# A change to a kernel

A Trainium2 kernel in raw Bass. Each change is traced through the code before it is run; then its result is given, and at the end why.

## The inputs

From the reference program:

~~~python
D_MODEL = 1024
BATCH = 1
SEQ = 512
DEPTH = 2
MEM_LEN = 256
N_EVEN = (DEPTH + 1) // 2
N_ODD = DEPTH // 2
MIX_WIDTH = D_MODEL
EPS = 1e-6
Q_BLOCK = 128
HGRN_DIM = 128
HGRN_WIDTH = MIX_WIDTH // 2
HGRN_HEADS = HGRN_WIDTH // HGRN_DIM
HGRN_CHUNK = 64
DIFF_WIDTH = MIX_WIDTH - HGRN_WIDTH
DIFF_HEADS = 4
DIFF_V_DIM = DIFF_WIDTH // DIFF_HEADS
DIFF_QK_DIM = DIFF_V_DIM // 2
FOX_WIDTH = MIX_WIDTH // 2
FOX_HEADS = 8
FOX_DIM = FOX_WIDTH // FOX_HEADS
CONV_CH = MIX_WIDTH - FOX_WIDTH
CONV_WIDTH = 31
XATTN_HEADS = 4
XATTN_DIM = D_MODEL // XATTN_HEADS
D_FF = 2816
EVEN_IN = 4 * HGRN_WIDTH + 3 * DIFF_WIDTH
EVEN_SPLITS = [HGRN_WIDTH, 2 * HGRN_WIDTH, 3 * HGRN_WIDTH, 4 * HGRN_WIDTH,
               4 * HGRN_WIDTH + DIFF_WIDTH, 4 * HGRN_WIDTH + 2 * DIFF_WIDTH]
ODD_IN = 3 * FOX_WIDTH + FOX_HEADS + 2 * CONV_CH
ODD_SPLITS = [FOX_WIDTH, 2 * FOX_WIDTH, 3 * FOX_WIDTH, 3 * FOX_WIDTH + FOX_HEADS,
              3 * FOX_WIDTH + FOX_HEADS + CONV_CH]
~~~

The reference program's inputs, by name, type and shape:

~~~text
x: float32 [1, 512, 1024]
mem: float32 [1, 256, 1024]
ffn_norm_pre: float32 [2, 2, 1024]
ffn_norm_post: float32 [2, 2, 1024]
ffn_w_gate: float32 [2, 2, 1024, 2816]
ffn_w_up: float32 [2, 2, 1024, 2816]
ffn_w_down: float32 [2, 2, 2816, 1024]
mix_norm_pre: float32 [2, 1024]
mix_norm_post: float32 [2, 1024]
even_w_in: float32 [1, 1024, 3584]
even_w_out: float32 [1, 1024, 1024]
hgrn_lb_logits: float32 [1, 512]
hgrn_norm_g: float32 [1, 512]
diff_lambda: float32 [1, 4, 64]
diff_norm_g: float32 [1, 512]
odd_w_in: float32 [1, 1024, 2568]
odd_w_out: float32 [1, 1024, 1024]
fox_f_bias: float32 [1, 8]
conv_w: float32 [1, 31, 512]
conv_b: float32 [1, 512]
conv_ln_g: float32 [1, 512]
conv_ln_b: float32 [1, 512]
xattn_norm_pre: float32 [2, 1024]
xattn_norm_post: float32 [2, 1024]
mem_norm_g: float32 [2, 1024]
xattn_w_q: float32 [2, 1024, 1024]
xattn_w_kv: float32 [2, 1024, 2048]
xattn_w_o: float32 [2, 1024, 1024]
~~~

## The kernel

This version passes the check below. Parts that the changes do not touch are left out, as marked.

~~~python
import math
from collections import Counter
import numpy as np
import concourse.bass as bass
from concourse import mybir
D = 1024
SEQ = 512
MEM = 256
FF = 2816
DEPTH = 2
assert (DEPTH + 1) // 2 == 1
P = 128
KT = D // P
TT = SEQ // P
MT = MEM // P
EPS = 1e-6
GC = 512
PK = 2
RAW_SLOTS = 4
SPLIT_SLOTS = 4
LOOKAHEAD = 3
HEAD = 128
FOX_HEADS = 8
CONV_W = 31
CONV_T = 4
FF_PASSES = ((0, 6), (6, 5))
NEG = -1e30
FFN_PRE, FFN_POST, MIX_PRE, MIX_POST, X_PRE, X_POST = 0, 32, 64, 80, 96, 112
MEM_G, HGRN_G, DIFF_G, CONV_B, LN_G, LN_B, CONV_TAPS = 128, 144, 148, 152, 156, 160, 164
N_VEC = CONV_TAPS + CONV_W * CONV_T
def stages():
    out = []
    def ffn(l, j):
        for n, (g0, ng) in enumerate(FF_PASSES):
            out.append(("gate_up", l, (j, n), ng, KT // PK))
            out.append(("down", l, (j, n), 2, ng))
    for l in range(DEPTH):
        ffn(l, 0)
        out.append(("even_in", l, None, 7, 4) if l % 2 == 0 else ("odd_in", l, None, 6, 4))
        out.append(("mix_out", l, None, 2, 4))
        out.append(("kv", l, None, 4, 4))
        out.append(("xq", l, None, 2, 4))
        out.append(("xo", l, None, 2, 4))
        ffn(l, 1)
    return out
EVEN_COLS = [("a_f", 512), ("a_q", 0), ("a_g", 1536), ("a_i", 1024), ("b_q", 2048), ("b_k", 2560), ("b_v", 3072)]
ODD_COLS = [("d_a", 1544), ("d_g", 2056), ("c_f", 1536), ("c_q", 0), ("c_k", 512), ("c_v", 1024)]
TOKEN_MAJOR = ("a_i", "b_v", "c_v")
DIFF_STEPS = [(h, b) for h in range(4) for b in range(TT)]
FOX_STEPS = [(h, b) for h in range(4) for b in range(TT)]
X_STEPS = [(h, b) for h in range(2) for b in range(TT)]
LEVELS = [64, 32, 16, 8, 4, 2, 1]
CROSS = [(1, 0), (2, 1), (3, 2), (2, 0), (3, 1), (3, 0)]
def build(nc, A, out):
    f32, f32r, bf16, i8 = mybir.dt.float32, mybir.dt.float32r, mybir.dt.bfloat16, mybir.dt.int8
    ALU, ACT, AX = mybir.AluOpType, mybir.ActivationFunctionType, mybir.AxisListType
    MUL, ADD, SUB = ALU.mult, ALU.add, ALU.subtract
    LAM_INIT = 0.8 - 0.6 * math.exp(-0.3 * 0)
    FLOAT = 4
    top = [(int(nc.sbuf_base) + 511) // 512 * 512]
    def place(name, shape, dt=f32, at=None, size=FLOAT):
        n = (int(np.prod(shape[1:])) * size + 31) // 32 * 32
        if at is None:
            at = top[0]
            top[0] += n
        assert at + n <= nc.sbuf_usable_end, (name, at + n - nc.sbuf_usable_end)
        return nc.alloc_sbuf_tensor_at(name, shape, dt, offset=at)
    NB = 4 * SEQ
    h = place("h", [P, KT, SEQ])
    y_at = top[0]
    y = place("y", [P, KT, SEQ])
    x_at = top[0]
    xhi = place("xhi", [P, KT, SEQ], f32r)
    xlo = place("xlo", [P, KT, SEQ], f32r)
    raw = place("raw", [P, RAW_SLOTS, PK, GC])
    whi = place("whi", [P, SPLIT_SLOTS, PK, GC], f32r)
    wlo = place("wlo", [P, SPLIT_SLOTS, PK, GC], f32r)
    memT = place("memT", [P, KT, MEM])
    ring = place("ring", [P, 4, SEQ])
    rsb = place("rsb", [P, SEQ])
    diag = place("diag", [P, TT, P])
    ident = place("ident", [P, P])
    ones = place("ones", [P, P])
    vec = place("vec", [P, N_VEC])
    neg_half = place("neg_half", [P, 16])
    var = place("var", [P, 16])
    rstd = place("rstd", [P, 16])
    rstd_in = place("rstd_in", [P, TT])
# ... lines 89 to 97 left out
    level_mask = place("level_mask", [P, len(LEVELS) + 1, P], i8, size=1)
# ... lines 99 to 109 left out
    mid_hi = place("mid_hi", [P, 12, SEQ], f32r, at(0))
    mid_lo = place("mid_lo", [P, 12, SEQ], f32r, at(6144))
# ... lines 112 to 114 left out
    a_k = place("a_k", [P, 4, SEQ], f32, at(NB))
    a_q = place("a_q", [P, 4, SEQ], f32, at(2 * NB))
    a_g = place("a_g", [P, 4, SEQ], f32, at(3 * NB))
    a_v = place("a_v", [P, TT, SEQ], f32, at(4 * NB))
    b_q = place("b_q", [P, 4, SEQ], f32, at(5 * NB))
    b_k = place("b_k", [P, 4, SEQ], f32, at(6 * NB))
    b_v = place("b_v", [P, TT, SEQ], f32, at(7 * NB))
    alibi = place("alibi", [4, SEQ], f32r, at(8 * NB))
    soft = place("soft", [P, 4, SEQ], f32, y_at)
    logf = place("logf", [P, 4, SEQ], f32, y_at + NB * FLOAT)
    cross = place("cross", [P, 24, P], f32, y_at)
    lv = place("lv", [P, 2, 4 * SEQ], f32, x_at)
    scoresT = place("scoresT", [P, 16, P], f32, x_at + 2 * NB * FLOAT)
    kd2 = place("kd2", [P, 4, 2, P], f32, x_at + 3 * NB * FLOAT)
    kd3 = place("kd3", [P, 4, P], f32, x_at + (3 * NB + 1024) * FLOAT)
    probs = place("probs", [P, 2, 2, SEQ], f32, x_at)
    probsT = place("probsT", [P, 2 * TT, P], f32, x_at + NB * FLOAT)
    U0 = CONV_W - 1
    UN = CONV_T * (U0 + SEQ)
# ... lines 134 to 147 left out
    PS = nc.alloc_psum_tensor("ps", [P, 8, 512], f32)
    flat = lambda t: t.rearrange("p a b -> p (a b)")
    blocks_of = lambda b0, b1: PS[:, b0:b1, :].rearrange("p a (b j) -> p (a b) j", j=P)
    def sem(name):
        return nc.alloc_semaphore(name)
# ... lines 153 to 155 left out
    hi_made, lo_made, pieces_used = map(sem, ("hi_made", "lo_made", "pieces_used"))
# ... lines 157 to 163 left out
    h_squared, h_summed, ring_squared, ring_summed = map(sem, (
        "h_squared", "h_summed", "ring_squared", "ring_summed"))
    var_ready, rstd_ready, diag_ready, spread_ready, spread_used = map(sem, (
        "var_ready", "rstd_ready", "diag_ready", "spread_ready", "spread_used"))
    gate_scaled, up_scaled, gate_silu, product_ready, mid_hi_ready, mid_lo_ready = map(sem, (
        "gate_scaled", "up_scaled", "gate_silu", "product_ready", "mid_hi_ready", "mid_lo_ready"))
    y_ready, proj_ready, v_ready, y_mixed = map(sem, ("y_ready", "proj_ready", "v_ready", "y_mixed"))
    scores_ready, negmax_ready, exp_done, probs_ready = map(sem, (
        "scores_ready", "negmax_ready", "exp_done", "probs_ready"))
    probsT_ready, probsT_copied, o_ready, o_copied = map(sem, (
        "probsT_ready", "probsT_copied", "o_ready", "o_copied"))
    softplus_ready, level_diff, level_exp, level_ready, level_scores, level_merged = map(sem, (
        "softplus_ready", "level_diff", "level_exp", "level_ready", "level_scores", "level_merged"))
    decay_ready, cross_ready, cross_scores, cross_copied, cum_ready, cum_hi_ready, cum_lo_ready = map(sem, (
        "decay_ready", "cross_ready", "cross_scores", "cross_copied", "cum_ready", "cum_hi_ready", "cum_lo_ready"))
    sigmoid_ready, conv_ready, conv_summed, conv_centred, conv_scaled = map(sem, (
        "sigmoid_ready", "conv_ready", "conv_summed", "conv_centred", "conv_scaled"))
    y_silu = sem("y_silu")
    STAGES = stages()
    total_pieces = sum(ng * n for _, _, _, ng, n in STAGES) - 3 * (DEPTH // 2)
    def group_pieces(kind, g, n):
        return 1 if kind == "odd_in" and ODD_COLS[g][0] == "c_f" else n
    def straight_groups(ng):
        return 2 if ng % 2 == 0 else 1
    def column_name(kind, g):
        return {"even_in": EVEN_COLS, "odd_in": ODD_COLS}[kind][g][0] if kind in ("even_in", "odd_in") else ""
    def from_h(kind, arg):
        return kind in ("even_in", "odd_in", "xq") or (kind == "gate_up" and arg[1] == 0)
    def gain_of(kind, l, arg):
        return {"even_in": MIX_PRE, "odd_in": MIX_PRE, "xq": X_PRE}[kind] + l * KT if kind != "gate_up" else \
            FFN_PRE + (2 * l + arg[0]) * KT
    def ends_sublayer(kind, arg):
        return kind in ("mix_out", "xo") or (kind == "down" and arg[1] == 1)
    def post_gain(kind, l, arg):
        return {"mix_out": MIX_POST, "xo": X_POST}[kind] + l * KT if kind != "down" else \
            FFN_POST + (2 * l + arg[0]) * KT
    def diff_block(i):
        return i // TT, i % TT
    class Engine:
        def __init__(self, eng, chain):
            self.eng, self.chain = eng, chain
            self.made, self.seen, self.last = Counter(), Counter(), None
            self.piece = self.group = 0
        def run(self, ins, s=None, n=1):
            s = self.chain if s is None else s
            self.made[s.name] += n
            ins.then_inc(s, n)
            self.last = (s, self.made[s.name])
        def own(self):
            self.eng.wait_ge(*self.last)
        def await_(self, s, n=1):
            self.seen[s.name] += n
            self.eng.wait_ge(s, self.seen[s.name])
        def release_banks(self):
            self.eng.wait_ge(*self.last).then_inc(bank_free[self.group % 2], 1)
        def group_done(self):
            self.eng.wait_ge(pieces_used, self.piece + SPLIT_SLOTS)
# ... lines 221 to 244 left out
        def load(base, g, halves):
            slot = base % RAW_SLOTS
            sp.wait_ge(lo_made, base + 1 + 4 * g)
            for dst, src in halves(slot):
                sp.dma_start(dst, src).then_inc(raw_full[slot], 16)
        def two_rows(w, k0, c0):
            def halves(slot):
                for i in range(2):
                    yield raw[:, slot, i, :], w[(k0 + i) * P:(k0 + i + 1) * P, c0:c0 + GC]
            return halves
        def gate_and_up(l, j, kp, c0):
            def halves(slot):
                for i, name in enumerate(("ffn_w_gate", "ffn_w_up")):
                    w = A[name][l, j].rearrange("(k p) n -> p k n", p=P)
                    yield raw[:, slot, :, i * 256:(i + 1) * 256], w[:, 2 * kp:2 * kp + 2, bass.ds(c0, 256)]
            return halves
        def forget_rows(w, c0):
            def halves(slot):
                dst = raw[:, slot].rearrange("p a (b n) -> p (a b) n", n=P)
                src = w.rearrange("(k p) n -> p k n", p=P)
                for i in range(2):
                    yield dst[:, 4 * i:4 * i + 4, :], src[:, 4 * i:4 * i + 4, c0:c0 + P]
            return halves
        piece = 0
        for kind, l, arg, ng, np_ in STAGES:
# ... lines 270 to 306 left out
    def _(pool):
        E = Engine(pool, pool_step)
        g = nc.gpsimd
        def on_diagonal(t, pattern):
            E.run(g.memset(t, 0.0))
            E.own()
            E.run(g.affine_select(out=t, in_=t, compare_op=ALU.not_equal, fill=1.0, base=0,
                                  pattern=pattern, channel_multiplier=1))
# ... lines 315 to 330 left out
        E.run(g.affine_select(out=causal_neg[:], in_=causal_neg[:], compare_op=ALU.is_ge, fill=NEG, base=0,
                              pattern=[[-1, P]], channel_multiplier=1))
# ... lines 333 to 346 left out
        def power(n):
            E.await_(var_ready)
            E.run(g.tensor_tensor(rstd[:, 0:n], var[:, 0:n], neg_half[:, 0:n], ALU.pow), rstd_ready)
        power(MT)
        products = 0
        for kind, l, arg, ng, np_ in STAGES:
# ... lines 353 to 355 left out
                def multiply(n):
                    pool.wait_ge(gate_silu, n)
                    pool.wait_ge(up_scaled, n)
                    g.tensor_tensor(up[:], gate[:], up[:], MUL).then_inc(product_ready, 1)
# ... lines 360 to 374 left out
    def _(act):
        E = Engine(act, scalar_step)
        a = nc.scalar.activation
        def split(base, g=0):
            slot = base % RAW_SLOTS
            act.wait_ge(raw_full[slot], 32 * (base // RAW_SLOTS + 1) + 32 * g)
            act.wait_ge(pieces_used, base + 1 + 4 * g)
            a(flat(whi[:, slot]), flat(raw[:, slot]), ACT.Copy).then_inc(hi_made, 1)
        def split_next():
            if E.piece + LOOKAHEAD < total_pieces:
                split(E.piece + LOOKAHEAD)
            E.piece += 1
        def open_input(gain):
            for k in range(KT):
                E.await_(h_ready)
                E.run(a(xhi[:, k, :], h[:, k, :], ACT.Copy, scale=vec[:, gain + k:gain + k + 1]), xhi_ready)
            split(E.piece + LOOKAHEAD)
            for k in range(KT):
                E.run(a(y[:, k, :], h[:, k, :], ACT.Square), h_squared)
        def square_into_ring(src):
            n = E.made[ring_squared.name]
            if n >= 4:
                act.wait_ge(ring_summed, n - 3)
            E.run(a(ring[:, n % 4, :], src, ACT.Square), ring_squared)
        def input_from_y(ready=None):
            for k in range(KT):
                if ready is not None:
                    E.await_(ready)
                E.run(a(xhi[:, k, :], y[:, k, :], ACT.Copy), xhi_ready)
        def memory_input(l):
            for k in range(KT):
                E.run(a(m_hi[:, k, :], memT[:, k, :], ACT.Copy,
                        scale=vec[:, MEM_G + l * KT + k:MEM_G + l * KT + k + 1]), m_hi_ready)
# ... lines 408 to 440 left out
        for kind, l, arg, ng, np_ in STAGES:
# ... lines 442 to 452 left out
            if kind == "gate_up":
                def body(base, g, n, tile, skip_split=False):
                    for kp in range(4):
                        if not (skip_split and kp == 0):
                            split(base + kp + LOOKAHEAD, g)
                    act.wait_ge(gate_scaled, n)
                    a(gate[:], gate[:], ACT.Silu).then_inc(gate_silu, 1)
                    act.wait_ge(product_ready, n)
                    a(mid_hi[:, tile, :], up[:], ACT.Copy).then_inc(mid_hi_ready, 1)
                first = straight_groups(ng)
                for q in range(first):
# ... lines 464 to 468 left out
                mids += ng
                E.made[mid_hi_ready.name] = mids
                E.last = (mid_hi_ready, mids)
                E.piece += 4 * ng
                E.group += ng
                continue
            for g in range(ng):
                for kp in range(group_pieces(kind, g, np_)):
                    if early and g == 0 and kp == 0:
                        E.piece += 1
                    else:
                        split_next()
                bank = 4 * (E.group % 2)
                name = column_name(kind, g)
                if kind in ("mix_out", "xo", "down"):
                    if ends_sublayer(kind, arg):
                        for c in range(4):
                            E.await_(y_ready)
                            square_into_ring(y[:, 4 * g + c, :])
                    else:
# ... lines 489 to 499 left out
                else:
                    E.await_(proj_ready)
                    if name == "a_f":
                        E.run(a(a_k[:], a_b[:], ACT.Sigmoid, scale=-1.0))
# ... lines 504 to 516 left out
                        E.own()
                        E.run(a(c_z[:, 1, :], c_z[:, 1, :], ACT.Ln, bias=ones[0:FOX_HEADS, 0:1]), softplus_ready)
                        E.await_(cum_ready)
                        E.run(a(cum_hi[:], c_z[:, 0, :], ACT.Copy), cum_hi_ready)
                E.group += 1
            if kind == "even_in":
                for n in range(len(LEVELS)):
                    E.await_(level_diff)
                    E.run(a(lv[:, n % 2, :], lv[:, n % 2, :], ACT.Exp), level_exp)
                act.wait_ge(level_scores, len(LEVELS))
                E.run(a(lv[:, 0, :], flat(a_b[:]), ACT.Exp), decay_ready)
                E.run(a(tile_decay[:], a_b[:].rearrange("p h (t j) -> p h t j", j=P)[:, :, :, P - 1], ACT.Exp),
                      decay_ready)
                E.await_(level_diff)
                E.run(a(lv[:, 1, :], lv[:, 1, :], ACT.Exp), decay_ready)
                E.await_(cross_scores)
# ... lines 533 to 560 left out
    def _(dve):
        E = Engine(dve, vector_step)
        v = nc.vector
        def split(base, g=0):
            slot = base % RAW_SLOTS
            dve.wait_ge(hi_made, base + 1 + 4 * g)
            v.tensor_tensor(flat(wlo[:, slot]), flat(raw[:, slot]), flat(whi[:, slot]).bitcast(f32),
                            SUB).then_inc(lo_made, 1)
        def split_next():
            if E.piece + LOOKAHEAD < total_pieces:
                split(E.piece + LOOKAHEAD)
            E.piece += 1
        def make_diag(cols):
            E.run(v.tensor_tensor(diag[:], ident[:].unsqueeze(1).broadcast_to([P, TT, P]),
                                  cols.unsqueeze(2).broadcast_to([P, TT, P]), MUL), diag_ready)
        def variance(src, n, cols):
            E.run(v.tensor_scalar(var[:, 0:cols], src, 1.0 / n, EPS, MUL, ADD), var_ready)
        def input_stats(bank):
            E.await_(h_summed)
            variance(PS[:, bank, 0:TT], D, TT)
            E.await_(rstd_ready)
            E.run(v.tensor_copy(rstd_in[:], rstd[:, 0:TT]))
            make_diag(rstd[:, 0:TT])
        def input_spread(bank):
            E.await_(spread_ready)
            E.run(v.tensor_copy(rsb[:], PS[:, bank + 1, :]), spread_used)
            E.own()
        def input_lo(k, gain=None):
            E.await_(xhi_ready)
            if gain is None:
                E.run(v.tensor_tensor(xlo[:, k, :], y[:, k, :], xhi[:, k, :].bitcast(f32), SUB), xlo_ready)
            else:
                E.run(v.scalar_tensor_tensor(out=xlo[:, k, :], in0=h[:, k, :], scalar=vec[:, gain + k:gain + k + 1],
                                             in1=xhi[:, k, :].bitcast(f32), op0=MUL, op1=SUB), xlo_ready)
        def memory_lo(l):
            for k in range(KT):
                E.await_(m_hi_ready)
                c = MEM_G + l * KT + k
                E.run(v.scalar_tensor_tensor(out=m_lo[:, k, :], in0=memT[:, k, :], scalar=vec[:, c:c + 1],
                                             in1=m_hi[:, k, :].bitcast(f32), op0=MUL, op1=SUB), m_lo_ready)
# ... lines 601 to 617 left out
        def attention(n_steps, nk_of, scale, differential, meanwhile=None):
# ... lines 619 to 646 left out
        E.run(v.tensor_reduce(out=lam[:, 0:2], in_=lam_in[:, 0:4:2, :], axis=AX.X, op=ADD), lam_exp)
# ... lines 648 to 685 left out
        def convolve(n):
            for _ in range(n):
                next(conv_left, None)
# ... lines 689 to 693 left out
        for n_stage, (kind, l, arg, ng, np_) in enumerate(STAGES):
# ... lines 695 to 697 left out
            if kind == "gate_up":
                def body(base, g, n, tile, with_stats=False, bank=0):
# ... lines 700 to 707 left out
                    if started:
                        dve.wait_ge(product_ready, n - 1)
                    v.tensor_tensor(gate[:], PS[:, bank:bank + 2, :],
                                    rsb[:].unsqueeze(1).broadcast_to([P, 2, SEQ]), MUL).then_inc(gate_scaled, 1)
                    if started:
                        dve.wait_ge(mid_lo_ready, n - 1)
                    v.tensor_tensor(up[:], PS[:, bank + 2:bank + 4, :],
                                    rsb[:].unsqueeze(1).broadcast_to([P, 2, SEQ]), MUL).then_inc(up_scaled, 1)
                    dve.wait_ge(up_scaled, n).then_inc(bank_free[bank // 4], 1)
                    dve.wait_ge(mid_hi_ready, n)
                    v.tensor_tensor(mid_lo[:, tile, :], up[:], mid_hi[:, tile, :].bitcast(f32),
                                    SUB).then_inc(mid_lo_ready, 1)
# ... lines 720 to 731 left out
                continue
            if kind == "mix_out":
                memory_lo(l)
            first_bank = 4 * (E.group % 2)
            if kind == "odd_in":
                E.run(v.memset(u[:, :, 0:U0], 0.0))
            for g in range(ng):
                bank = 4 * (E.group % 2)
                name = column_name(kind, g)
                for kp in range(group_pieces(kind, g, np_)):
                    split_next()
                    if stats and g == 0 and kp == 0:
                        input_stats(other)
                    if kind == "odd_in" and g >= 3:
                        convolve(5)
                if stats and g == 0:
                    input_spread(other)
                if kind in ("down", "mix_out", "xo"):
                    E.group_done()
                    for c in range(4):
                        k = 4 * g + c
                        if kind == "down" and arg[1] == 1:
                            E.run(v.tensor_tensor(y[:, k, :], PS[:, bank + c, :], y[:, k, :], ADD), y_ready)
                        else:
                            E.run(v.tensor_copy(y[:, k, :], PS[:, bank + c, :]), y_ready)
                    E.release_banks()
                elif name in TOKEN_MAJOR or (kind == "kv" and g >= 2):
                    pass
# ... lines 760 to 795 left out
                    if name == "d_g":
                        E.await_(sigmoid_ready)
                        E.run(v.tensor_tensor(u[:, :, U0:], u[:, :, U0:], sg[:], MUL))
                        E.own()
                E.group += 1
            if kind == "even_in":
                E.group_done()
                E.run(v.memset(scoresT[:], 0.0))
                bflat = flat(a_b[:])
                def halves(t, L):
                    t = t.rearrange("p (b r j) -> p b r j", r=2, j=L)
                    return t[:, :, 0, :], t[:, :, 1, :]
                def level_sub(n):
                    L = LEVELS[n]
                    nb = 4 * SEQ // (2 * L)
                    left, right = halves(bflat, L)
                    ref = left[:, :, L - 1:L].broadcast_to([P, nb, L])
                    if n >= 2:
                        dve.wait_ge(level_scores, n - 1)
                    dl, dr = halves(lv[:, n % 2, :], L)
                    E.run(v.tensor_tensor(dl, ref, left, SUB))
                    E.run(v.tensor_tensor(dr, right, ref, SUB), level_diff)
                def level_mul(n):
                    L = LEVELS[n]
                    E.await_(level_exp)
                    dl, dr = halves(lv[:, n % 2, :], L)
                    kl, _ = halves(flat(a_k[:]), L)
                    _, qr = halves(flat(a_q[:]), L)
                    E.run(v.tensor_tensor(dl, dl, kl, MUL))
                    E.run(v.tensor_tensor(dr, dr, qr, MUL), level_ready)
                def level_merge(n):
                    E.await_(level_scores)
                    if n:
                        dve.wait_ge(level_merged, n)
                    E.run(v.copy_predicated(scoresT[:], level_mask[:, n, :].unsqueeze(1).broadcast_to([P, 16, P]),
                                            blocks_of(4 * (n % 2), 4 * (n % 2) + 4)), level_merged)
                n_levels = len(LEVELS)
                level_sub(0)
                for n in range(n_levels):
                    if n + 1 < n_levels:
                        level_sub(n + 1)
                    level_mul(n)
                    if n >= 1:
                        level_merge(n - 1)
                level_merge(n_levels - 1)
                level_merge(n_levels)
                b4 = a_b[:].rearrange("p h (t j) -> p (h t) j", j=P)
                E.run(v.tensor_tensor(lv[:, 1, :].rearrange("p (t j) -> p t j", j=P),
                                      b4[:, :, P - 1:P].broadcast_to([P, 16, P]), b4, SUB), level_diff)
                E.await_(decay_ready, 3)
                E.run(v.tensor_tensor(lv[:, 0, :], lv[:, 0, :], flat(a_q[:]), MUL))
                E.run(v.tensor_tensor(lv[:, 1, :], lv[:, 1, :], flat(a_k[:]), MUL))
                E.own()
# ... lines 849 to 906 left out
    def _(pe):
        E = Engine(pe, None)
        mm = nc.tensor.matmul
        def three(out_ap, lh, ll, rh, rl, start, stop):
            mm(out_ap, lh, rl, start=start, stop=False)
            mm(out_ap, ll, rh, start=False, stop=False)
            return mm(out_ap, lh, rh, start=False, stop=stop)
        def spread(bank):
            E.await_(diag_ready)
            for t in range(TT):
                last = mm(PS[:, bank, t * P:(t + 1) * P], ones[:], diag[:, t, :], start=True, stop=True)
            E.run(last, spread_ready)
        def column_sums(bank, c0, tile, start, stop):
            for t in range(TT):
                last = mm(PS[:, bank, c0 + t:c0 + t + 1], tile[:, t * P:(t + 1) * P], ones[:, 0:1],
                          start=start and t == 0, stop=stop and t == TT - 1, skip_group_check=True)
            return last
        unread = [False, False]
        def wait_banks(group):
            if group >= 2:
                pe.wait_ge(bank_free[group % 2], group // 2)
            if unread[group % 2]:
                E.await_(spread_used)
                unread[group % 2] = False
        def attention(n_steps, qk, blocks, pv):
            e0, c0, o0 = E.seen[exp_done.name], E.seen[probsT_copied.name], E.seen[o_copied.name]
            def scores(i):
                if i >= 2:
                    pe.wait_ge(exp_done, e0 + 2 * (i - 1))
                E.run(qk(i), scores_ready)
            scores(0)
            scores(1)
            for i in range(n_steps):
                bl = blocks(i)
                E.await_(probs_ready, len({m for m, _ in bl}))
                if i >= 1:
                    pe.wait_ge(probsT_copied, c0 + i)
                for n, (m, kt) in enumerate(bl):
                    last = nc.tensor.transpose(blocks_of(4, 6)[:, n, :], probs[:, i % 2, m, kt * P:(kt + 1) * P],
                                               ident[:])
                E.run(last, probsT_ready)
                if i + 2 < n_steps:
                    scores(i + 2)
                pe.wait_ge(probsT_copied, c0 + i + 1)
                if i >= 2:
                    pe.wait_ge(o_copied, o0 + i - 1)
                E.run(pv(i, PS[:, 6 + i % 2, :]), o_ready)
            E.seen[exp_done.name] = e0 + 2 * n_steps
            E.seen[probsT_copied.name] = c0 + n_steps
            E.seen[o_copied.name] = o0 + n_steps
            pe.wait_ge(exp_done, e0 + 2 * n_steps)
            pe.wait_ge(o_copied, o0 + n_steps)
        def weights(base, g=0):
            pe.wait_ge(lo_made, base + 1 + RAW_SLOTS + 4 * g)
        def feature_major(slot, kp, n_kp, bank, src_hi, src_lo, k_of, n=SEQ):
            for i in range(PK):
                k = k_of(kp, i)
                for c in range(4):
                    cols = slice(c * P, (c + 1) * P)
                    last = three(PS[:, bank + c, 0:n], whi[:, slot, i, cols], wlo[:, slot, i, cols],
                                 src_hi[:, k, :], src_lo[:, k, :], kp + i == 0, kp == n_kp - 1 and i == PK - 1)
            return last
        def token_major(slot, kp, n_kp, bank, src_hi, src_lo, tiles):
            for i in range(PK):
                k = 2 * kp + i
                for t in range(tiles):
                    toks = slice(t * P, (t + 1) * P)
                    last = three(PS[:, bank + t, :], src_hi[:, k, toks], src_lo[:, k, toks],
                                 whi[:, slot, i, :], wlo[:, slot, i, :], kp + i == 0,
                                 kp == n_kp - 1 and i == PK - 1)
            return last
        def forget_gates(slot, bank):
            w = [t[:, slot].rearrange("p a (b n) -> p (a b) n", n=P) for t in (whi, wlo)]
            for k in range(KT):
                last = three(PS[:, bank, :], w[0][:, k, :], w[1][:, k, :], xhi[:, k, :], xlo[:, k, :],
                             k == 0, k == KT - 1)
            return last
        T = nc.tensor.transpose
        pe.wait_ge(x_loaded, 16)
        pe.wait_ge(consts_ready, 1)
        for k in range(KT):
            for t in range(TT):
                last = T(PS[:, k, t * P:(t + 1) * P], x_in[:, t, k * P:(k + 1) * P], ident[:])
            E.run(last, transposed)
        pe.wait_ge(rows_loaded, 16 * 13)
        pe.wait_ge(h_ready, 1)
        n1 = CONV_TAPS - MEM_G
        n2 = CONV_W * CONV_T
        T(PS[:, 0, 0:P], rows[:, 0, :], ident[:])
        T(PS[:, 0, P:P + n1], rows[0:n1, 1, :], ident[0:n1, 0:n1])
        E.run(T(PS[:, 0, CONV_TAPS:CONV_TAPS + n2], rows[0:n2, 2, :], ident[0:n2, 0:n2]), transposed)
        pe.wait_ge(h_ready, KT)
        E.await_(mem_scaled, MT)
        memo = PS[:, 4:8, :].rearrange("p a (b j) -> p (a b) j", j=MEM)
# ... lines 1001 to 1007 left out
        for kind, l, arg, ng, np_ in STAGES:
# ... lines 1009 to 1014 left out
            if kind == "gate_up":
                def body(base, g, group, n, with_stats=False):
                    bank = 4 * (group % 2)
                    for kp in range(4):
                        weights(base + kp, g)
                        if kp == 0:
                            pe.wait_ge(bank_free[group % 2], group // 2 + n)
                        pe.wait_ge(xlo_ready, x_ready + 2 * kp + 2)
                        slot = (base + kp) % SPLIT_SLOTS
                        feature_major(slot, kp, 4, bank, xhi, xlo, lambda a_, b_: 2 * a_ + b_).then_inc(pieces_used, 1)
                        if with_stats and kp == 2:
                            input_sums(group)
# ... lines 1027 to 1029 left out
                def input_sums(group):
                    wait_banks(group + 1)
                    for k in range(KT):
                        E.await_(h_squared)
                        last = column_sums(4 * ((group + 1) % 2), 0, y[:, k, :], k == 0, k == KT - 1)
                    E.run(last, h_summed)
# ... lines 1036 to 1041 left out
                        body(E.piece + 4 * (first + q), 2 * i, E.group + first + q, i)
                E.piece += 4 * ng
                E.group += ng
                continue
            if kind == "down":
                m0, mids = mids, mids + np_
            for g in range(ng):
                wait_banks(E.group)
                bank = 4 * (E.group % 2)
                other = 4 * ((E.group + 1) % 2)
                name = column_name(kind, g)
                n_kp = group_pieces(kind, g, np_)
                for kp in range(n_kp):
                    weights(E.piece)
                    slot = E.piece % SPLIT_SLOTS
                    if kind == "down":
                        pe.wait_ge(mid_lo_ready, m0 + kp + 1)
                        last = feature_major(slot, kp, n_kp, bank, mid_hi, mid_lo, lambda a_, b_: 2 * a_ + b_)
                    elif kind == "kv":
                        pe.wait_ge(m_lo_ready, E.seen[m_lo_ready.name])
                        last = feature_major(slot, kp, 4, bank, m_hi, m_lo, lambda a_, b_: 2 * a_ + b_, MEM) \
                            if g < 2 else token_major(slot, kp, 4, bank, m_hi, m_lo, MT)
                    else:
                        pe.wait_ge(xlo_ready, x_ready + (KT if name == "c_f" else 2 * kp + 2))
                        last = forget_gates(slot, bank) if name == "c_f" else \
                            token_major(slot, kp, 4, bank, xhi, xlo, TT) if name in TOKEN_MAJOR else \
                            feature_major(slot, kp, 4, bank, xhi, xlo, lambda a_, b_: 2 * a_ + b_)
                    last.then_inc(pieces_used, 1)
                    E.piece += 1
                    if stats and g == 0 and kp == 2:
                        wait_banks(E.group + 1)
# ... lines 1073 to 1086 left out
                for c in range(4):
                    E.await_(ring_squared)
                    E.run(column_sums(other, 0, ring[:, E.made[ring_summed.name] % 4, :], False, c == 3), ring_summed)
                spread(bank + 1)
                unread[bank // 4] = True
            if kind == "even_in":
                for q in range(2):
                    wait_banks(E.group + q)
                for n in range(len(LEVELS) + 1):
                    if n < len(LEVELS):
                        E.await_(level_ready)
                    if n >= 2:
                        pe.wait_ge(level_merged, n - 1)
                    for b in range(16):
                        tok = slice(b * P, (b + 1) * P)
                        lhs, rhs = (lv[:, n % 2, tok],) * 2 if n < len(LEVELS) else \
                            (flat(a_k[:])[:, tok], flat(a_q[:])[:, tok])
                        last = mm(blocks_of(4 * (n % 2), 4 * (n % 2) + 4)[:, b, :], lhs, rhs, start=True, stop=True)
                    E.run(last, level_scores)
                pe.wait_ge(level_merged, len(LEVELS) + 1)
                E.await_(cross_ready)
                kd = lv[:, 1, :].rearrange("p (h t j) -> p h t j", t=TT, j=P)
                for hd in range(4):
                    for n, (i, j) in enumerate(CROSS):
                        key = kd[:, hd, j, :] if i - j == 1 else kd2[:, hd, j, :] if i - j == 2 else kd3[:, hd, :]
                        last = mm(blocks_of(0, 6)[:, 6 * hd + n, :], key,
# ... lines 1113 to 1124 left out
                def qk(i):
                    hd, qb = i // TT, i % TT
                    nk = (qb + 1) * P
                    for m in range(2):
                        o = PS[:, 2 * (i % 2) + m, :]
                        r = slice(64 * m, 64 * m + 64)
                        mm(o[:, 0:nk], b_q[r, hd, qb * P:nk], b_k[r, hd, 0:nk], start=True, stop=False)
                        mm(o[:, 0:nk], head_sel[0:4, hd, :], alibi[:, 0:nk], start=False, stop=False)
                        last = mm(o[:, qb * P:nk], ident_bf[:], causal_neg[:], start=False, stop=True)
                    return last
                def pv(i, o):
                    hd, qb = i // TT, i % TT
                    for kt in range(qb + 1):
                        last = mm(o[:, 0:P], b_v[:, kt, hd * P:(hd + 1) * P], probsT[:, kt, :],
                                  start=kt == 0, stop=kt == qb)
                    return last
# ... lines 1141 to 1152 left out
                def qk(i):
                    pair, qb = i // TT, i % TT
                    nk = (qb + 1) * P
                    for m in range(2):
                        o = PS[:, 2 * (i % 2) + m, :]
                        r = slice(64 * m, 64 * m + 64)
                        sel = head_sel[:, 2 * pair + m, :]
                        mm(o[:, 0:nk], c_q[r, pair, qb * P:nk], c_k[r, pair, 0:nk], start=True, stop=False)
                        mm(o[:, 0:nk], sel, cum_lo[:, 0:nk], start=False, stop=False)
                        mm(o[:, 0:nk], sel, cum_hi[:, 0:nk], start=False, stop=False)
                        last = mm(o[:, qb * P:nk], ident_bf[:], causal_neg[:], start=False, stop=True)
                    return last
                def pv(i, o):
                    pair, qb = i // TT, i % TT
                    for m in range(2):
                        c = (2 * pair + m) * 64
                        for kt in range(qb + 1):
                            last = mm(o[64 * m:64 * m + 64, 0:P], c_v[:, kt, c:c + 64],
                                      probsT[:, m * (qb + 1) + kt, :], start=kt == 0, stop=kt == qb)
                    return last
# ... lines 1173 to 1186 left out
                def qk(i):
                    pair, qb = i // TT, i % TT
                    for m in range(2):
                        for kt in range(2):
                            ft = 2 * (2 * pair + m) + kt
                            last = mm(PS[:, 2 * (i % 2) + m, 0:MEM], x_q[:, ft, qb * P:(qb + 1) * P], x_k[:, ft, :],
                                      start=kt == 0, stop=kt == 1)
                    return last
                def pv(i, o):
                    pair = i // TT
                    for m in range(2):
                        for half in range(2):
                            n = 2 * m + half
                            c = (4 * pair + n) * P
                            for kt in range(MT):
                                last = mm(o[:, n * P:(n + 1) * P], x_v[:, kt, c:c + P], probsT[:, 2 * m + kt, :],
                                          start=kt == 0, stop=kt == MT - 1)
                    return last
# ... lines 1205 to 1212 left out
INPUTS = ["x", "mem", "ffn_norm_pre", "ffn_norm_post", "ffn_w_gate", "ffn_w_up", "ffn_w_down",
# ... lines 1214 to 1216 left out
def kernel(**inputs):
# ... lines 1218 to 1221 left out
    for name in INPUTS:
        a = np.ascontiguousarray(inputs[name])
        arrays[name + "_dram"] = a
        tensors[name] = nc.dram_tensor(name + "_dram", a.shape, mybir.dt.from_np(a.dtype), kind="ExternalInput").ap()
    out = nc.dram_tensor("out_dram", (1, SEQ, D), mybir.dt.float32, kind="ExternalOutput").ap()
# ... lines 1227 to 1230 left out
~~~

## The check

Each version is built for the chip and then run in the instruction-level simulator with its race detector on. The run must end, and the outputs must be finite and agree with the reference within bounds. A version can fail by a data race, a semaphore race, a deadlock, NaN or inf, wrong values, a read of memory that it has not written, or a refusal by the build. The simulator fills memory that was never written with NaN and refuses most reads of bytes that still belong to an earlier tile.

## Change 1, to the kernel above

~~~diff
--- before.py
+++ after.py
@@ -76,6 +76,7 @@
     whi = place("whi", [P, SPLIT_SLOTS, PK, GC], f32r)
     wlo = place("wlo", [P, SPLIT_SLOTS, PK, GC], f32r)
     memT = place("memT", [P, KT, MEM])
+    ring_at = top[0]
     ring = place("ring", [P, 4, SEQ])
     rsb = place("rsb", [P, SEQ])
     diag = place("diag", [P, TT, P])
@@ -123,8 +124,8 @@
     soft = place("soft", [P, 4, SEQ], f32, y_at)
     logf = place("logf", [P, 4, SEQ], f32, y_at + NB * FLOAT)
     cross = place("cross", [P, 24, P], f32, y_at)
-    lv = place("lv", [P, 2, 4 * SEQ], f32, x_at)
-    scoresT = place("scoresT", [P, 16, P], f32, x_at + 2 * NB * FLOAT)
+    lv = place("lv", [P, 2, 4 * SEQ], f32, y_at)
+    scoresT = place("scoresT", [P, 16, P], f32, ring_at)
     kd2 = place("kd2", [P, 4, 2, P], f32, x_at + 3 * NB * FLOAT)
     kd3 = place("kd3", [P, 4, P], f32, x_at + (3 * NB + 1024) * FLOAT)
     probs = place("probs", [P, 2, 2, SEQ], f32, x_at)
@@ -167,7 +168,7 @@
         "var_ready", "rstd_ready", "diag_ready", "spread_ready", "spread_used"))
     gate_scaled, up_scaled, gate_silu, product_ready, mid_hi_ready, mid_lo_ready = map(sem, (
         "gate_scaled", "up_scaled", "gate_silu", "product_ready", "mid_hi_ready", "mid_lo_ready"))
-    y_ready, proj_ready, v_ready, y_mixed = map(sem, ("y_ready", "proj_ready", "v_ready", "y_mixed"))
+    y_tile_done, y_ready, proj_ready, v_ready, y_mixed = map(sem, ("y_tile_done", "y_ready", "proj_ready", "v_ready", "y_mixed"))
     scores_ready, negmax_ready, exp_done, probs_ready = map(sem, (
         "scores_ready", "negmax_ready", "exp_done", "probs_ready"))
     probsT_ready, probsT_copied, o_ready, o_copied = map(sem, (
@@ -181,6 +182,11 @@
     y_silu = sem("y_silu")
     STAGES = stages()
     total_pieces = sum(ng * n for _, _, _, ng, n in STAGES) - 3 * (DEPTH // 2)
+    A_GROUPS = 4
+    def b_pieces(n):
+        return min(2 + 3 * n // 2, 12)
+    def straight(kind, ng):
+        return A_GROUPS if kind == "even_in" else ng
     def group_pieces(kind, g, n):
         return 1 if kind == "odd_in" and ODD_COLS[g][0] == "c_f" else n
     def straight_groups(ng):
@@ -472,7 +478,7 @@
                 E.piece += 4 * ng
                 E.group += ng
                 continue
-            for g in range(ng):
+            for g in range(straight(kind, ng)):
                 for kp in range(group_pieces(kind, g, np_)):
                     if early and g == 0 and kp == 0:
                         E.piece += 1
@@ -520,10 +526,27 @@
                         E.run(a(cum_hi[:], c_z[:, 0, :], ACT.Copy), cum_hi_ready)
                 E.group += 1
             if kind == "even_in":
-                for n in range(len(LEVELS)):
-                    E.await_(level_diff)
-                    E.run(a(lv[:, n % 2, :], lv[:, n % 2, :], ACT.Exp), level_exp)
-                act.wait_ge(level_scores, len(LEVELS))
+                base, done = E.piece, LOOKAHEAD
+                b_bank = 4 * (E.group % 2)
+                def split_to(done, n):
+                    for p in range(done, n):
+                        split(base + p)
+                    return n
+                for n in range(len(LEVELS) + 1):
+                    if n < len(LEVELS):
+                        E.await_(level_diff)
+                        E.run(a(lv[:, n % 2, :], lv[:, n % 2, :], ACT.Exp), level_exp)
+                    done = split_to(done, b_pieces(n) + LOOKAHEAD)
+                done = split_to(done, 12 + LOOKAHEAD)
+                E.piece += 12
+                E.group_done()
+                E.group += 2
+                E.await_(proj_ready, 2)
+                for t in range(TT):
+                    E.run(a(b_v[:, t, :], PS[:, b_bank + t, :], ACT.Copy, scale=rstd_in[:, t:t + 1]), v_ready)
+                E.release_banks()
+                E.group += 1
+                act.wait_ge(level_scores, 2 * len(LEVELS))
                 E.run(a(lv[:, 0, :], flat(a_b[:]), ACT.Exp), decay_ready)
                 E.run(a(tile_decay[:], a_b[:].rearrange("p h (t j) -> p h t j", j=P)[:, :, :, P - 1], ACT.Exp),
                       decay_ready)
@@ -735,7 +758,7 @@
             first_bank = 4 * (E.group % 2)
             if kind == "odd_in":
                 E.run(v.memset(u[:, :, 0:U0], 0.0))
-            for g in range(ng):
+            for g in range(straight(kind, ng)):
                 bank = 4 * (E.group % 2)
                 name = column_name(kind, g)
                 for kp in range(group_pieces(kind, g, np_)):
@@ -747,9 +770,15 @@
                 if stats and g == 0:
                     input_spread(other)
                 if kind in ("down", "mix_out", "xo"):
-                    E.group_done()
+                    by_tile = ends_sublayer(kind, arg) and g == 1
+                    if not by_tile:
+                        E.group_done()
                     for c in range(4):
                         k = 4 * g + c
+                        if by_tile and c < 3:
+                            E.await_(y_tile_done)
+                        elif by_tile:
+                            E.group_done()
                         if kind == "down" and arg[1] == 1:
                             E.run(v.tensor_tensor(y[:, k, :], PS[:, bank + c, :], y[:, k, :], ADD), y_ready)
                         else:
@@ -799,8 +828,21 @@
                         E.own()
                 E.group += 1
             if kind == "even_in":
-                E.group_done()
                 E.run(v.memset(scoresT[:], 0.0))
+                base, done = E.piece, LOOKAHEAD
+                b_bank = 4 * (E.group % 2)
+                level_bank = 4 - b_bank
+                def split_to(done, n):
+                    for p in range(done, n):
+                        split(base + p)
+                    return n
+                def b_group(dst, bank):
+                    E.piece += 4
+                    E.group_done()
+                    E.run(v.tensor_tensor(dst[:], PS[:, bank:bank + 4, :],
+                                          rsb[:].unsqueeze(1).broadcast_to([P, 4, SEQ]), MUL), proj_ready)
+                    E.release_banks()
+                    E.group += 1
                 bflat = flat(a_b[:])
                 def halves(t, L):
                     t = t.rearrange("p (b r j) -> p b r j", r=2, j=L)
@@ -811,7 +853,7 @@
                     left, right = halves(bflat, L)
                     ref = left[:, :, L - 1:L].broadcast_to([P, nb, L])
                     if n >= 2:
-                        dve.wait_ge(level_scores, n - 1)
+                        dve.wait_ge(level_scores, 2 * (n - 1))
                     dl, dr = halves(lv[:, n % 2, :], L)
                     E.run(v.tensor_tensor(dl, ref, left, SUB))
                     E.run(v.tensor_tensor(dr, right, ref, SUB), level_diff)
@@ -824,21 +866,32 @@
                     E.run(v.tensor_tensor(dl, dl, kl, MUL))
                     E.run(v.tensor_tensor(dr, dr, qr, MUL), level_ready)
                 def level_merge(n):
-                    E.await_(level_scores)
-                    if n:
-                        dve.wait_ge(level_merged, n)
-                    E.run(v.copy_predicated(scoresT[:], level_mask[:, n, :].unsqueeze(1).broadcast_to([P, 16, P]),
-                                            blocks_of(4 * (n % 2), 4 * (n % 2) + 4)), level_merged)
+                    for half in range(2):
+                        E.await_(level_scores)
+                        if n:
+                            dve.wait_ge(level_merged, 2 * n - 1 + half)
+                        bank = level_bank + 2 * half
+                        E.run(v.copy_predicated(scoresT[:, 8 * half:8 * half + 8, :],
+                                                level_mask[:, n, :].unsqueeze(1).broadcast_to([P, 8, P]),
+                                                blocks_of(bank, bank + 2)), level_merged)
                 n_levels = len(LEVELS)
                 level_sub(0)
-                for n in range(n_levels):
+                for n in range(n_levels + 1):
                     if n + 1 < n_levels:
                         level_sub(n + 1)
-                    level_mul(n)
+                    if n < n_levels:
+                        level_mul(n)
                     if n >= 1:
                         level_merge(n - 1)
-                level_merge(n_levels - 1)
+                    done = split_to(done, b_pieces(n) + LOOKAHEAD)
+                    for m, dst in ((4, b_q), (8, b_k)):
+                        if b_pieces(n) >= m > b_pieces(n - 1):
+                            b_group(dst, b_bank)
                 level_merge(n_levels)
+                done = split_to(done, 12 + LOOKAHEAD)
+                E.piece += 4
+                E.group_done()
+                E.group += 1
                 b4 = a_b[:].rearrange("p h (t j) -> p (h t) j", j=P)
                 E.run(v.tensor_tensor(lv[:, 1, :].rearrange("p (t j) -> p t j", j=P),
                                       b4[:, :, P - 1:P].broadcast_to([P, 16, P]), b4, SUB), level_diff)
@@ -966,6 +1019,16 @@
                     last = three(PS[:, bank + c, 0:n], whi[:, slot, i, cols], wlo[:, slot, i, cols],
                                  src_hi[:, k, :], src_lo[:, k, :], kp + i == 0, kp == n_kp - 1 and i == PK - 1)
             return last
+        def last_piece(slot, kp, bank, src_hi, src_lo, k_of):
+            for c in range(4):
+                cols = slice(c * P, (c + 1) * P)
+                for i in range(PK):
+                    k = k_of(kp, i)
+                    last = three(PS[:, bank + c, :], whi[:, slot, i, cols], wlo[:, slot, i, cols],
+                                 src_hi[:, k, :], src_lo[:, k, :], False, i == PK - 1)
+                if c < 3:
+                    E.run(last, y_tile_done)
+            return last
         def token_major(slot, kp, n_kp, bank, src_hi, src_lo, tiles):
             for i in range(PK):
                 k = 2 * kp + i
@@ -1045,7 +1108,7 @@
                 continue
             if kind == "down":
                 m0, mids = mids, mids + np_
-            for g in range(ng):
+            for g in range(straight(kind, ng)):
                 wait_banks(E.group)
                 bank = 4 * (E.group % 2)
                 other = 4 * ((E.group + 1) % 2)
@@ -1054,16 +1117,19 @@
                 for kp in range(n_kp):
                     weights(E.piece)
                     slot = E.piece % SPLIT_SLOTS
+                    by_tile = ends_sublayer(kind, arg) and g == 1 and kp == n_kp - 1
                     if kind == "down":
                         pe.wait_ge(mid_lo_ready, m0 + kp + 1)
-                        last = feature_major(slot, kp, n_kp, bank, mid_hi, mid_lo, lambda a_, b_: 2 * a_ + b_)
+                        last = last_piece(slot, kp, bank, mid_hi, mid_lo, lambda a_, b_: 2 * a_ + b_) if by_tile else \
+                            feature_major(slot, kp, n_kp, bank, mid_hi, mid_lo, lambda a_, b_: 2 * a_ + b_)
                     elif kind == "kv":
                         pe.wait_ge(m_lo_ready, E.seen[m_lo_ready.name])
                         last = feature_major(slot, kp, 4, bank, m_hi, m_lo, lambda a_, b_: 2 * a_ + b_, MEM) \
                             if g < 2 else token_major(slot, kp, 4, bank, m_hi, m_lo, MT)
                     else:
                         pe.wait_ge(xlo_ready, x_ready + (KT if name == "c_f" else 2 * kp + 2))
-                        last = forget_gates(slot, bank) if name == "c_f" else \
+                        last = last_piece(slot, kp, bank, xhi, xlo, lambda a_, b_: 2 * a_ + b_) if by_tile else \
+                            forget_gates(slot, bank) if name == "c_f" else \
                             token_major(slot, kp, 4, bank, xhi, xlo, TT) if name in TOKEN_MAJOR else \
                             feature_major(slot, kp, 4, bank, xhi, xlo, lambda a_, b_: 2 * a_ + b_)
                     last.then_inc(pieces_used, 1)
@@ -1090,20 +1156,45 @@
                 spread(bank + 1)
                 unread[bank // 4] = True
             if kind == "even_in":
+                base = E.piece
+                b_bank = 4 * (E.group % 2)
+                level_bank = 4 - b_bank
+                wait_banks(E.group)
+                def b_piece(p):
+                    g, kp = divmod(p, 4)
+                    if g and kp == 0:
+                        wait_banks(E.group + g + 1)
+                    weights(base + p)
+                    slot = (base + p) % SPLIT_SLOTS
+                    last = token_major(slot, kp, 4, b_bank, xhi, xlo, TT) if g == 2 else \
+                        feature_major(slot, kp, 4, b_bank, xhi, xlo, lambda a_, b_: 2 * a_ + b_)
+                    last.then_inc(pieces_used, 1)
+                done = 0
+                for n in range(len(LEVELS) + 1):
+                    while done < b_pieces(n):
+                        b_piece(done)
+                        done += 1
+                    if n == 0:
+                        wait_banks(E.group + 1)
+                    if n < len(LEVELS):
+                        E.await_(level_ready)
+                    for half in range(2):
+                        if n >= 1:
+                            pe.wait_ge(level_merged, 2 * n - 1 + half)
+                        for b in range(8 * half, 8 * half + 8):
+                            tok = slice(b * P, (b + 1) * P)
+                            lhs, rhs = (lv[:, n % 2, tok],) * 2 if n < len(LEVELS) else \
+                                (flat(a_k[:])[:, tok], flat(a_q[:])[:, tok])
+                            last = mm(blocks_of(level_bank, level_bank + 4)[:, b, :], lhs, rhs, start=True, stop=True)
+                        E.run(last, level_scores)
+                while done < 12:
+                    b_piece(done)
+                    done += 1
+                E.piece += 12
+                E.group += 3
                 for q in range(2):
                     wait_banks(E.group + q)
-                for n in range(len(LEVELS) + 1):
-                    if n < len(LEVELS):
-                        E.await_(level_ready)
-                    if n >= 2:
-                        pe.wait_ge(level_merged, n - 1)
-                    for b in range(16):
-                        tok = slice(b * P, (b + 1) * P)
-                        lhs, rhs = (lv[:, n % 2, tok],) * 2 if n < len(LEVELS) else \
-                            (flat(a_k[:])[:, tok], flat(a_q[:])[:, tok])
-                        last = mm(blocks_of(4 * (n % 2), 4 * (n % 2) + 4)[:, b, :], lhs, rhs, start=True, stop=True)
-                    E.run(last, level_scores)
-                pe.wait_ge(level_merged, len(LEVELS) + 1)
+                pe.wait_ge(level_merged, 2 * (len(LEVELS) + 1))
                 E.await_(cross_ready)
                 kd = lv[:, 1, :].rearrange("p (h t j) -> p h t j", t=TT, j=P)
                 for hd in range(4):
~~~

### Trace

1. Hunks in order.
 - `ring_at = top[0]` records the address of `ring`.
 - `lv` moves from `x_at` to `y_at`, and `scoresT` from `x_at + 2*NB*FLOAT` to `ring_at`.
 - Semaphore `y_tile_done` is new.
 - `A_GROUPS`, `b_pieces` and `straight` are new.
 - ACT: the straight loop stops after 4 groups of `even_in`; a loop mixes level exps with splits, then evacuates `b_v`.
 - DVE: the same loop cut; the last group of a sublayer is drained tile by tile; `b_group` is added; `level_merge` goes in halves; the `group_done` before the levels goes.
 - PE: `last_piece`, `b_piece`, and levels confined to `level_bank`.

2. Sizes. `lv` is 2 x 2048 floats and `y` is 8 x 512 = 4096 floats, so it fits exactly. `scoresT` is 16 x 128 = 2048 floats and `ring` is 4 x 512 = 2048 floats, also exact. No allocation grows.

3. Group numbers. The first ffn has groups 6 + 2 + 5 + 2 = 15, so `even_in` starts at group 15, and after four straight groups `E.group` = 19. `b_bank` is 4 and `level_bank` is 0 on both PE and DVE; ACT computes `b_bank` = 4.

4. Do the bank releases match, given that all three b groups use banks 4 to 7 while the parity alternates?
 - PE `wait_banks(19)` wants `bank_free[1]` >= 9, given by groups 1, 3, ..., 17.
 - `wait_banks(20)` wants `bank_free[0]` >= 10, the tenth being group 18 (`a_i`, ACT).
 - `b_k`: `wait_banks(E.group + 2)` = 21 wants `bank_free[1]` >= 10, supplied by DVE's release of `b_q` with `E.group` 19.
 - `b_v`: 22 wants `bank_free[0]` >= 11, supplied by the `b_k` release with `E.group` 20.
 - ACT sets `E.group += 2`, releases as 21, so `bank_free[1]` = 11, and ends at 22. DVE ends at 22 and PE at 19 + 3 = 22.
 The later `wait_banks(22)` and `wait_banks(23)` need 11 and 11. The alternation is consistent.

5. Piece schedule: `b_pieces` for n = 0..7 is 2, 3, 5, 6, 8, 9, 11, 12, and `b_pieces(-1)` is 2 + (-3)//2 = 0. Splits for base+0..2 are already made by the straight lookahead, hence `done = LOOKAHEAD`. At step n ACT and DVE split through index `b_pieces(n)+2`; that split needs piece `b_pieces(n)-2` used, and PE issues pieces up to `b_pieces(n)-1` before level n.

6. Can the loop hang?
 - n=0: PE runs pieces 0 and 1, already split, and waits `level_ready` 1. DVE has issued both subs and waits `level_exp` 1; ACT has it from `level_diff` 1. No circle.
 - n=2: PE runs piece 3, and piece 4 waits for the `b_q` release. DVE at n=2 needs `level_scores` >= 4 for `level_sub(3)` (PE level 1, already issued), `level_exp` 3, and splits base+6 and base+7, which need pieces 2 and 3. Then 5 >= 4 > 3, so `b_group(b_q)` waits pieces 0..3 and releases. Piece 4 follows.
 - n=4: 8 >= 8 > 6, so `b_k` is released after pieces 4..7. PE asks for it only at piece 8, at n=5.
 - n=7: PE runs piece 11, whose split base+11 was made at n=5 (9+3 = 12). Halves wait `level_merged` 13 and 14, from `level_merge(6)`. Split base+14 needs piece 10, used at n=6.
 ACT then waits for 12 pieces and `proj_ready` twice, none of which depends on later ACT work. The cycle question closes.

7. Half counts. After `level_merge(n-1)` half h, `level_merged` is 2(n-1)+h+1 = 2n-1+h. PE waits exactly that before overwriting banks `level_bank + 2h` and the next, and DVE waits the same before its read-modify-write of `scoresT`. The rows 8h..8h+7 match two banks of four blocks. DVE reads banks 0-1 while PE writes 2-3; the Trainium skill's PSUM page makes collisions a matter of one bank and quadrant, so these are apart.

8. `lv` reuse. `level_sub(n)` overwrites the buffer of level n-2 after `level_scores` >= 2(n-1), which is both halves of it. ACT's decay write waits 14, so level 6 in `lv[:, 0]` is read; level 7 reads `a_k` and `a_q`. DVE's write of `lv[:, 1]` follows `level_merge(n_levels)`.

9. What else lives in `y`? The squares of h in y are read by PE before `h_summed`, which DVE awaited in `input_stats`. `soft` and `logf` feed the `a_f` scan; their last readers fall in left-out lines. The printed levels read `a_b`, made from them, and the `a_q` and `a_g` groups lie between.

10. `cross` occupies floats 0..3071 of y, so all of `lv[:, 0]` and half of `lv[:, 1]`. Is it written while PE reads `kd = lv[:, 1, :]`? ACT has `E.await_(cross_scores)` before the left-out lines, and the 24 score blocks fill six banks at 6 blocks per head, so a signal per head would split banks. The increment itself is not printed; a single one after the loop would close this.

11. `scoresT` in `ring`. The memset follows DVE's wait for the earlier ring statistics, since the variance of the previous sublayer comes from `ring_summed`. The next printed ring writer is ACT at `mix_out`, behind `y_ready`, behind PE pieces issued after the score products. Any ring use for head norms inside the mixer is left out.

12. Why the moves: xhi and xlo must survive until piece 11. `kd2` and `kd3` lie in xlo, and their writes come after DVE's final `group_done` for all 12 pieces. `probs` comes later still. PE skips an `xlo_ready` wait in `b_piece`, but the straight groups already waited `x_ready + 8`.

13. `last_piece`: c outside, i inside, start False; every such stage has `n_kp` of 4 or 5, so an earlier piece opened each bank. PE increments `y_tile_done` for c = 0, 1, 2, and DVE awaits three and then `group_done`. The TensorE page states that matmuls complete in program order. DVE reads bank+c while PE writes a later bank. The conditions on both engines are the same.

14. `rsb` and `rstd_in` are not rewritten during the b groups. Removing the early `group_done` leaves `a_b` covered by the own-waits in the `a_q` and `a_g` releases, and `a_k`/`a_q` by `level_exp` from ACT, whose `a_i` release waits on its own last instruction.

15. Weighing: counts, banks and waits all agree. The riskiest new access is `cross` over `lv` in y, held by `E.await_(cross_scores)`; next is `scoresT` in `ring`. Both lean on partly unprinted lines, but nothing printed contradicts them. The forecast is a pass.

Verdict before the run: it passes the check (chance of passing: 77 in 100).

### Result

The version passed the check.

## Why change 1 passed

A near version read memory that it had not written, or went out of bounds:

~~~text
RuntimeError: Attempt to read data for sbuf tensor sg_109 (id: 66) accessed memory that's potentially conflicting with
  - mid_hi_86 (line 67, 
~~~

From that version to this one:

~~~diff
--- before.py
+++ after.py
@@ -542,4 +542,5 @@
                 E.group_done()
                 E.group += 2
+                E.await_(proj_ready, 2)
                 for t in range(TT):
                     E.run(a(b_v[:, t, :], PS[:, b_bank + t, :], ACT.Copy, scale=rstd_in[:, t:t + 1]), v_ready)
~~~

The rule comes from the code: `await_` adds n to `E.seen` and waits for that running total, so every increment of `proj_ready` must be counted once on ACT.

Before the change, `b_q` and `b_k` passed through ACT's group loop, whose `else` branch has `E.await_(proj_ready)`. Cutting the loop with `straight(kind, ng)` drops those two awaits, while `b_group` on DVE still increments `proj_ready` twice. The added `E.await_(proj_ready, 2)` accounts for both.

The near version differs by that line alone. Its data for `b_v` was still safe, since `E.group_done()` covers all 12 pieces, but the count stayed two short. Every later ACT await of `proj_ready` could then pass two increments early. By `d_g`, the second group of `odd_in`, ACT needs only the increments that came before `d_a`. Its sigmoid can then read `sg` before DVE has written it, while those bytes still hold `mid_hi`. The message names exactly that pair, `sg_109` and `mid_hi_86`. That the reader is ACT's sigmoid and the writer DVE is likely: those lines are left out, though `sigmoid_ready` on DVE points to it.

The trace in hindsight. The forecast was right. Steps 3 to 8 carry it: `b_pieces`, the bank totals and the half counts recount correctly. The closest approach to the deciding line is step 6, "`proj_ready` twice", which tests only whether that wait can hang; the trace never asked whether ACT's running total stays right for the later stages, which is what the line is for. Steps 9, 10, 11, 12 and 14 lean in part on left-out lines: readers of `soft` and `logf`, the writer of `cross`, ring use in the mixer, the writes to `kd2` and `kd3`, and the writers of `a_b` and `a_q`. The pass settles those doubts for the simulator; the chip was not run.

To carry over. When groups are moved out of a loop whose waits keep a running semaphore total, recount on each engine that every increment is still awaited or accounted for. A missing count may do no harm at that place and let a wait several stages later pass early.
